# A change to a kernel

A Trainium2 kernel in raw Bass. Each change is traced through the code before it is run; then its result is given, and at the end why.

## The inputs

From the reference program:

~~~python
D_MODEL = 2048
BATCH = 1
SEQ = 256
DEPTH = 1
CONF_WIDTH = D_MODEL // 2
CONF_KERNEL = 31
SCONV_WIDTH = D_MODEL // 2
SCONV_KERNEL = 3
HEAD_DIM = 64
N_Q_HEADS = (D_MODEL // 2) // HEAD_DIM
N_KV_HEADS = 4
Q_WIDTH = N_Q_HEADS * HEAD_DIM
KV_WIDTH = N_KV_HEADS * HEAD_DIM
WINDOW = 128
BLOCK = 128
N_BRANCH = 3
D_FF = 4 * D_MODEL
RMS_EPS = 1e-6
LN_EPS = 1e-5
IN_SPLITS = (CONF_WIDTH, CONF_WIDTH,
             SCONV_WIDTH, SCONV_WIDTH, SCONV_WIDTH,
             Q_WIDTH, KV_WIDTH, KV_WIDTH,
             N_BRANCH * D_MODEL)
IN_WIDTH = sum(IN_SPLITS)
kernel_name = "hybrid_conformer_shortconv_swa_sink_block"
_drawn_inputs = setup_inputs
def setup_inputs(seed: int = 0) -> dict:
    key = jax.random.key(seed)
    ks = jax.random.split(key, 20)
    f32 = jnp.float32
    def nrm(k, shape, scale):
        return jax.random.normal(k, shape, f32) * scale
    return {
        "x": nrm(ks[0], (BATCH, SEQ, D_MODEL), 1.0),
        "norm_mix_g": 1.0 + nrm(ks[1], (DEPTH, D_MODEL), 0.02),
        "w_in": nrm(ks[2], (DEPTH, D_MODEL, IN_WIDTH), D_MODEL ** -0.5),
        "gate_b": nrm(ks[3], (DEPTH, N_BRANCH, D_MODEL), 0.02),
        "conf_dw": nrm(ks[4], (DEPTH, CONF_KERNEL, CONF_WIDTH), CONF_KERNEL ** -0.5),
        "conf_ln_g": 1.0 + nrm(ks[5], (DEPTH, CONF_WIDTH), 0.02),
        "conf_ln_b": nrm(ks[6], (DEPTH, CONF_WIDTH), 0.02),
        "w_conf_out": nrm(ks[7], (DEPTH, CONF_WIDTH, D_MODEL), CONF_WIDTH ** -0.5),
        "sconv_w": nrm(ks[8], (DEPTH, SCONV_KERNEL, SCONV_WIDTH), SCONV_KERNEL ** -0.5),
        "w_sconv_out": nrm(ks[9], (DEPTH, SCONV_WIDTH, D_MODEL), SCONV_WIDTH ** -0.5),
        "sinks": nrm(ks[10], (DEPTH, N_Q_HEADS), 0.5),
        "w_attn_out": nrm(ks[11], (DEPTH, Q_WIDTH, D_MODEL), Q_WIDTH ** -0.5),
        "w_mix_out": nrm(ks[12], (DEPTH, D_MODEL, D_MODEL), D_MODEL ** -0.5),
        "norm_ffn_g": 1.0 + nrm(ks[13], (DEPTH, D_MODEL), 0.02),
        "w_up": nrm(ks[14], (DEPTH, D_MODEL, D_FF), D_MODEL ** -0.5),
        "w_down": nrm(ks[15], (DEPTH, D_FF, D_MODEL), D_FF ** -0.5),
        "final_g": 1.0 + nrm(ks[16], (D_MODEL,), 0.02),
    }
def setup_inputs(seed=0):
    import zlib
    import numpy as np
    out = dict(_drawn_inputs(seed))
    spreads = {}
    factors = {'norm_mix_g': 2.852,
     'gate_b': 8.0,
     'conf_ln_g': 60.392,
     'conf_ln_b': 64.0,
     'sinks': 64.0,
     'norm_ffn_g': 11.644,
     'final_g': 8.469}
    for name, (base, spread) in spreads.items():
        noise = np.random.default_rng([zlib.crc32(name.encode()), seed]).standard_normal(out[name].shape)
        drawn = base * np.exp(spread * noise) if base else spread * noise
        out[name] = __import__('jax').numpy.asarray(drawn.astype(out[name].dtype))
    for name, factor in factors.items():
        out[name] = (out[name] * factor).astype(out[name].dtype)
    return out
~~~

## The kernel

This version passes the check below. Parts that the changes do not touch are left out, as marked.

~~~python
import concourse.bass as bass
from concourse import mybir
from contextlib import ExitStack
F32 = mybir.dt.float32
F32R = mybir.dt.float32r
ACT = mybir.ActivationFunctionType
ALU = mybir.AluOpType
AX = mybir.AxisListType
P = 128
D = 2048
SEQ = 256
FF = 4 * D
NT = D // P
W2 = D // 2
HT = W2 // P
TAPS = 31
TAPS3 = 3
HD = 64
HEADS = W2 // HD
KVH = 4
KVW = KVH * HD
BLK = 128
SC = 3 * BLK
# ... lines 24 to 26 left out
COLS = 256
KT = 4
ROWS = KT * P
RING = 4
LOOKAHEAD = 3
KFULL = D // ROWS
DCOLS = 512
DKT = KT * COLS // DCOLS
DROWS = DKT * P
KDOWN = D // DROWS
# ... lines 37 to 40 left out
C_G = 6 * W2 + 2 * KVW
# ... lines 42 to 46 left out
        self.name, self.trips, self.slab0, self.group0 = name, trips, slab0, group0
# ... lines 48 to 53 left out
def plan():
    rows = [("glu", 4, [KFULL] * 2), ("short", 4, [KFULL] * 3), ("kv", 1, [KFULL] * 2),
# ... lines 56 to 59 left out
    for name, trips, groups in rows:
        ph = phases[name] = Phase(name, trips, groups, s, g)
        s, g = s + trips * ph.nslabs, g + trips * ph.ngroups
    for name, trips, groups in (("up", 4, [KFULL] * 2), ("down", NBLK // 2, [KDOWN] * 2)):
        ph = phases[name] = Phase(name, trips, groups, s, g)
        s, g = s + trips * ph.nslabs, g + trips * ph.ngroups
    return phases
PH = plan()
TOKEN_ROWS = ("B", "C", "A", "mix", "down")
BRANCH = {"A": 0, "B": 1, "C": 2}
ORDER = {"B": 0, "C": 1, "A": 2}
CHUNKS = FF // D
# ... lines 72 to 95 stand in the diff
CONV_B = dict(enumerate([1, 1, 2, 1, 0, 2, 2, 1, 1, 1, 2, 1]))
AT = {"scores": (2, 4), "top": (2, 4), "exp": ((3, 3), (6, 6)), "norm": (4, 7), "transpose": (6, 9),
      "copy": (6, 9), "values": (8, 11), "out": 10}
TAPS_SHORT, TAPS_B = sum(CONV_SHORT.values()), sum(CONV_B.values())
assert TAPS_SHORT + TAPS_B == TAPS
MIX_T = 2
X_PARTS = ((0, 256), (256, 512), (512, 1024), (1024, 1536), (1536, 2048))
# ... lines 103 to 132 left out
def slab_of(ph, c, t, k):
    return ph.slab0 + k + t * ph.nslabs + c * CHUNK_SLABS
def group_of(ph, c, t, n):
    return ph.group0 + n + t * ph.ngroups + c * CHUNK_GROUPS
def copies(ph, c, t, n):
    return group_of(ph, 0, t, n) + 1 if ph.name != "up" else PH["B"].group0 + n + (t + c * ph.trips) * ph.ngroups + 1
def build(nc, x, norm_mix_g, w_in, gate_b, conf_dw, conf_ln_g, conf_ln_b, w_conf_out, sconv_w,
# ... lines 140 to 143 left out
    with ctx:
        def sb(name, shape, dt=F32):
            return ctx.enter_context(nc.sbuf_tensor(name, shape, dt))
        def sem(name):
            return ctx.enter_context(nc.semaphore(name))
# ... lines 149 to 151 left out
        y_tok = sb("y_tok", [P, 2, D])
        h_hl = sb("h_hl", [P, NT, 2, SEQ], F32R)
        z_ba = sb("z_ba", [P, HT, 2, SEQ], F32R)
        merged = sb("merged", [P, NT, SEQ])
# ... lines 156 to 160 left out
        def view(name, whole, offset, shape, dt=F32):
            return nc.alloc_sbuf_tensor_at(name, shape, dt, offset=nc.lookup_mloc(whole).addr + 4 * offset)
        z_c = view("z_c", region, 0, [P, HT, 2, SEQ], F32R)
        glu = view("glu", region, GLU_AT, [P, HT, PADL + SEQ])
        conv = view("conv", region, CONV_AT, [P, HT, SEQ])
        m_hl = view("m_hl", region, 0, [P, NT, 2, SEQ], F32R)
        dw_rows = view("dw_rows", region, 0, [TAPS, W2])
        rows_g = view("rows_g", region, W2, [NT, P])
        rows_a = view("rows_a", region, W2 + P, [PR_A, P])
        rows_b = view("rows_b", region, W2 + 2 * P, [PR_B, P])
        x_square = view("x_square", merged, 0, [P, W2])
        x_square2 = view("x_square2", merged, W2, [P, W2])
        yg_tok = view("yg_tok", h_hl, 0, [P, 2, D])
        gf_row = view("gf_row", h_hl, 2 * D, [P, D])
        y_square = view("y_square", h_hl, 3 * D, [P, DCOLS])
        w_forms = view("w_forms", merged, 0, [P, 2, 4, DCOLS], F32R)
        a_forms = view("a_forms", z_ba, 0, [P, 4, 2, 4, P], F32R)
        merged_tok = view("merged_tok", merged, 0, [P, 2, D])
        square = view("square", z_ba, D, [P, DCOLS])
        q_t = sb("q_t", [P, HT, SEQ])
        w_sums = view("w_sums", q_t, 0, [P, 4, DCOLS])
        k_dup = sb("k_dup", [P, KVH, SEQ])
        v_tok = sb("v_tok", [P, 2, KVW])
        pair = [sb(f"pair{i}", [P, 2, SEQ]) for i in range(3)]
        wide_gate = sb("wide_gate", [P, 2, DCOLS])
        second = view("second", wide_gate, 0, [P, 2, SEQ])
        gate = view("gate", wide_gate, DCOLS, [P, 2, SEQ])
        p_part = view("p_part", wide_gate, DCOLS, [P, DCOLS])
        gated = sb("gated", [P, 2, (TAPS3 - 1) + SEQ])
        bias_row = view("bias_row", gated, 0, [P, DCOLS])
        product = view("product", pair[0], 0, [P, DCOLS])
        probs = sb("probs", [P, 2, 2, SC])
        probs_t = sb("probs_t", [P, 2, SC])
        q_now = sb("q_now", [P, 2, SEQ])
        k_now = sb("k_now", [P, 1, SEQ])
        v_now = sb("v_now", [P, 2, HD])
        mask = sb("mask", [P, SC])
        ident = sb("ident", [P, P])
        ones = sb("ones", [P, P])
        rstd = sb("rstd", [P, SEQ])
        stat = sb("stat", [P, SEQ])
        par = sb("par", [P, 512])
        sinkb = sb("sinkb", [P, HEADS])
        top = sb("top", [P, 2, 2, 2])
        neg_top = sb("neg_top", [P, 2, 2, 2])
        sink_d = sb("sink_d", [P, 2, 2, 2])
        sink_e = sb("sink_e", [P, 2, 2, 2])
# ... lines 208 to 212 left out
        acc = ctx.enter_context(nc.psum_tensor("acc", [P, 8, 512], F32))
        aux = [acc[:, 4 + i, :] for i in range(4)]
        raw_full = [sem(f"raw_full{i}") for i in range(RING)]
        hi_done, lo_done, slab_used = sem("hi_done"), sem("lo_done"), sem("slab_used")
        half_copied, half_sum, evac_done = sem("half_copied"), sem("half_sum"), sem("evac_done")
        zeroed, consts, par_t, par_ok = sem("zeroed"), sem("consts"), sem("par_t"), sem("par_ok")
        warm, rows_g_in, rows_in = sem("warm"), sem("rows_g_in"), sem("rows_in")
        x_in = [sem(f"x_in{i}") for i in range(5)]
        x_t, x_hi, h_lo, x_sq, x_sq2 = sem("x_t"), sem("x_hi"), sem("h_lo"), sem("x_sq"), sem("x_sq2")
        sum1, var1, root1, inv1, diag1, stat1, rstd1 = (sem(n) for n in (
            "sum1", "var1", "root1", "inv1", "diag1", "stat1", "rstd1"))
        glu_sig, glu_done, gated_done, short_step, z_b_f, z_b_hi, z_b_lo = (sem(n) for n in (
            "glu_sig", "glu_done", "gated_done", "short_step", "z_b_f", "z_b_hi", "z_b_lo"))
        conv_a, conv_b, conv_c = sem("conv_a"), sem("conv_b"), sem("conv_c")
        k_in, v_t, v_copied = sem("k_in"), sem("v_t"), sem("v_copied")
        q_ready, v_ready, s_ready, masked, top_step, exp_done, norm_step, t_ready, t_copied, o_ready, o_step = (
            sem(n) for n in ("q_ready", "v_ready", "s_ready", "masked", "top_step", "exp_done", "norm_step",
                             "t_ready", "t_copied", "o_ready", "o_step"))
        ln_v, ln_pe, ln_act = sem("ln_v"), sem("ln_pe"), sem("ln_act")
        bias_in, gate_sig, m_sum, m_t, m_hi, m_lo = (sem(n) for n in (
            "bias_in", "gate_sig", "m_sum", "m_t", "m_hi", "m_lo"))
        r_t, r_hi, r_sq, r_lo = sem("r_t"), sem("r_hi"), sem("r_sq"), sem("r_lo")
        sum2, var2, root2, inv2, diag2, stat2, rstd2 = (sem(n) for n in (
            "sum2", "var2", "root2", "inv2", "diag2", "stat2", "rstd2"))
# ... lines 237 to 243 stand in the diff
        scaled = [sem(f"scaled{i}") for i in range(4)]
        block = ctx.enter_context(nc.Block())
        def both(t2):
            return t2[:, None, :].to_broadcast((P, 2, SEQ))
        def both512(row):
            return row[:, None, :].to_broadcast((P, 2, DCOLS))
        def wide_rows(slab):
            return slab.rearrange("p (k b) n -> p k (b n)", k=DKT)
        def x_turned(i):
            return (aux[0], aux[1], aux[2], acc[:, 2, :], acc[:, 3, :])[i % 5]
# ... lines 254 to 265 left out
        def _(sp):
            def load_x(i):
                cols = slice(*X_PARTS[i])
                sp.dma_start(y_tok[:, :, cols], x[0][:, cols].rearrange("(b p) n -> p b n", p=P)).then_inc(x_in[i], 16)
            def load_slab(ph, c, t, k):
                n, i, _ = order_of(ph, c, t)[k]
                s = slab_of(ph, c, t, k)
                if ph.name in ("B", "C", "A"):
                    b = BRANCH[ph.name]
                    col = t * DCOLS
                    if n:
                        w = (w_conf_out, w_sconv_out, w_attn_out)[b]
                    else:
                        w, col = w_in, col + (C_G + b * D)
                    row = i * DROWS
                else:
                    w, starts = {"glu": (w_in, (C_AVAL, C_AGATE)), "short": (w_in, (C_C, C_BH, C_B)),
                                 "kv": (w_in, (C_K, C_V)), "q": (w_in, (C_Q, C_Q + COLS)),
                                 "mix": (w_mix_out, (0, DCOLS)), "up": (w_up, (0, COLS)),
                                 "down": (w_down, (0, DCOLS))}[ph.name]
                    step = DCOLS * 2 if ph.name in ("mix", "down") else COLS * (1 if ph.name in ("glu", "short") else 2)
                    col = t * step + starts[n]
                    row = i * (DROWS if ph.name in ("mix", "down") else ROWS)
                    if ph.name == "up":
# ... lines 290 to 299 stand in the diff
                else:
                    sp.dma_start(w_raw[:, k % RING], w[bass.ds(row, ROWS), bass.ds(col, COLS)]
                                 .rearrange("(a p) n -> p a n", p=P)).then_inc(raw_full[k % RING], 16)
            def trip(ph, c, t):
                if ph == "v tokens":
                    return
                for k in range(ph.nslabs):
                    if ph.name == "glu" and isinstance(t, int) and t == 0:
# ... lines 308 to 311 left out
                    if ph.name == "q" and k == 2 and t == 0:
                        sp.wait_ge(evac_done, PH["kv"].group0 + 1)
# ... lines 314 to 320 left out
                    if ph.name == "down" and isinstance(c, int) and c == CHUNKS - 1 and t == 0 and k == 8:
                        sp.wait_ge(slab_used, slab_of(ph, c, 0, 0))
# ... lines 323 to 326 left out
            def rows(dst, src, done):
                sp.dma_start(dst, src).then_inc(done, 16)
# ... lines 329 to 340 left out
            for i in range(4):
                b, cols = i // 2, slice((i % 2) * W2, (i % 2 + 1) * W2)
                sp.wait_ge(scaled[i], 1)
                sp.dma_start(out[0][b * P:(b + 1) * P, cols], yg_tok[:, b, cols]).then_inc(stored, 16)
            sp.wait_ge(stored, 64)
        @block.gpsimd
        def _(pool):
# ... lines 348 to 350 left out
            pool.affine_select(out=ident[:, :], in_=ident[:, :], compare_op=ALU.not_equal, fill=1.0, base=0,
# ... lines 352 to 354 left out
            for lo in (0, 2 * BLK):
                pool.affine_select(out=mask[:, lo:lo + BLK], in_=mask[:, lo:lo + BLK], compare_op=ALU.is_ge,
                                   fill=MASKED, base=0, pattern=[[-1, BLK]], channel_multiplier=1).then_inc(consts, 1)
            pool.affine_select(out=mask[:, BLK:2 * BLK], in_=mask[:, BLK:2 * BLK], compare_op=ALU.is_ge,
                               fill=MASKED, base=-1, pattern=[[1, BLK]], channel_multiplier=-1).then_inc(consts, 1)
            def forms_first(ph, c, t, k):
# ... lines 361 to 367 stand in the diff
                pool.tensor_tensor(w_sums[:, T1:T3 + 1, :], wide_rows(w_raw[:, y]), left, ALU.subtract).then_inc(t_raw, 1)
            def forms_second(ph, c, t, k):
# ... lines 370 to 383 stand in the diff
            trip(PH["down"], 0, 0)
            with pool.Fori(1, PH["down"].trips) as t:
                trip(PH["down"], 0, t)
            with pool.Fori(1, CHUNKS - 1) as c:
                with pool.Fori(0, PH["down"].trips) as t:
                    trip(PH["down"], c, t)
            for t in range(PH["down"].trips):
                trip(PH["down"], CHUNKS - 1, t)
        @block.scalar
        def _(act):
            def hi(ph, c, t, k):
# ... lines 395 to 398 left out
                act.wait_ge(raw_full[ahead % RING], raw_count(ph, c, t, ahead))
                if not (isinstance(s, int) and s == 0):
                    act.wait_ge(slab_used, s)
                q = ahead % RING
                if ahead - 1 in quads(ph, c, t):
                    act.activation(half_rows(w_hi[:, q], 1), half_rows(w_raw[:, q], 1), ACT.Copy).then_inc(hi_done, 1)
                else:
                    act.activation(w_hi[:, q], w_raw[:, q], ACT.Copy).then_inc(hi_done, 1)
            def forms_hi(ph, c, t, k):
                if k + 2 in quads(ph, c, t):
                    act.wait_ge(t_raw, quad_of(ph, c, t, k + 2) * 2 + 1)
                    act.activation(w_forms[:, 0, 0:2, :], w_sums[:, 0:2, :], ACT.Copy).then_inc(t_hi, 1)
                if k + 1 in quads(ph, c, t):
                    act.wait_ge(t_raw, quad_of(ph, c, t, k + 1) * 2 + 2)
                    act.activation(w_forms[:, 0, 2:4, :], w_sums[:, 2:4, :], ACT.Copy).then_inc(t_hi, 1)
            def first_product(ph, c, t, k):
                if not (isinstance(c, int) and c == 0 and isinstance(t, int) and t == 0):
                    act.wait_ge(p_sum, P_SUMS * pair_of(c, t))
                act.wait_ge(slab_used, slab_of(ph, c, t, k))
                act.activation(p_part[:, :], acc[:, P_BANK["P1"], :], ACT.Copy).then_inc(p_one, 1)
            def y_squares(j, waits):
                for b in range(2):
                    act.wait_ge(*waits[b])
                    if j or b:
                        act.wait_ge(y_sq, 2 * j + b)
                    act.activation(y_square[:, :], y_tok[:, b, j * DCOLS:(j + 1) * DCOLS], ACT.Square,
                                   accum_out=part_sq[:, 1, b, j:j + 1]).then_inc(y_sq, 1)
                    if j == NBLK - 1:
                        act.wait_ge(var3, b + 1)
                        act.activation(tok_stat[:, 1, b:b + 1], tok_stat[:, 0, b:b + 1], ACT.Sqrt).then_inc(root3, 1)
# ... lines 429 to 434 left out
            def x_squares(m):
                b, cols = m % 2, slice(m // 2 * W2, (m // 2 + 1) * W2)
# ... lines 437 to 442 left out
            def prologue(s):
                act.wait_ge(raw_full[s], 16)
                act.activation(w_hi[:, s], w_raw[:, s], ACT.Copy).then_inc(hi_done, 1)
# ... lines 446 to 500 left out
            def trip(ph, c, t):
                if ph == "v tokens":
                    return
                for k in range(ph.nslabs):
# ... lines 505 to 530 left out
                    if ends and ph.name not in TOKEN_ROWS:
                        act.wait_ge(slab_used, slab_of(ph, c, t, k) + 1)
                        if not (isinstance(g, int) and g == 0):
                            act.wait_ge(half_sum, g)
                        b = bank(ph, n)
                        act.activation(second[:, :, :], acc[:, b:b + 2, SEQ:], ACT.Copy).then_inc(half_copied, 1)
                    if ph.name == "glu":
                        if ends and n == 1:
                            act.wait_ge(evac_done, g + 1)
                            act.activation(gate[:, :, :], pair[1][:, :, :], ACT.Sigmoid).then_inc(glu_sig, 1)
                    if ph.name == "short" and ends and n == 2:
                        act.wait_ge(z_b_f, t + 1)
                        act.activation(z_ba[:, bass.ds(t * 2, 2), 0, :], pair[2][:, :, :], ACT.Copy).then_inc(z_b_hi, 1)
# ... lines 544 to 554 left out
                    if ph.name == "mix" and ends:
                        j = t * 2 + n
                        act.wait_ge(half_sum, g + 1)
                        act.wait_ge(evac_done, g + 1)
# ... lines 559 to 563 left out
                    if ph.name == "up":
# ... lines 565 to 567 left out
                            act.activation(mix_stat[:, 2, :], mix_stat[:, 1, :], ACT.Sqrt).then_inc(root2, 1)
                        if ends:
                            j = t * 2 + n
                            act.wait_ge(hid_f, c * 8 + j + 1)
                            act.activation(m_hl[:, bass.ds(j * 2, 2), 0, :], pair[n][:, :, :], ACT.Copy).then_inc(hid_hi, 1)
                            if n:
                                act.wait_ge(f_raw, c * 8 + t * 2 + 2)
# ... lines 575 to 583 stand in the diff
            act.wait_ge(rstd3, 2)
            act.wait_ge(y_gain, 2 * NBLK)
            act.activation(yg_tok[:, 1, 0:W2], yg_tok[:, 1, 0:W2], ACT.Copy, scale=tok_stat[:, 2, 1:2]).then_inc(scaled[2], 1)
        @block.vector
        def _(dve):
            def lo(ph, c, t, k):
                s = slab_of(ph, c, t, k)
                if isinstance(s, int) and s + LOOKAHEAD >= TOTAL:
                    return
                q = (k + LOOKAHEAD) % RING
                dve.wait_ge(hi_done, s + (LOOKAHEAD + 1))
                if k + LOOKAHEAD - 1 in quads(ph, c, t):
                    dve.tensor_tensor(half_rows(w_lo[:, q], 1), half_rows(w_raw[:, q], 1),
                                      half_rows(w_hi[:, q], 1).bitcast(F32), ALU.subtract).then_inc(lo_done, 1)
                else:
                    dve.tensor_tensor(w_lo[:, q], w_raw[:, q], w_hi[:, q].bitcast(F32), ALU.subtract).then_inc(lo_done, 1)
            def forms_lo(ph, c, t, k, part):
                dve.wait_ge(t_hi, quad_of(ph, c, t, k) * 2 + part + 1)
# ... lines 602 to 637 stand in the diff
                form = [pair[2][:, f // 2, f % 2 * P:(f % 2 + 1) * P] for f in range(4)]
                base = c * 8 + t * 2
                if not (isinstance(c, int) and c == 0 and isinstance(t, int) and t == 0):
                    dve.wait_ge(f_lo, c * 4 + t)
                dve.tensor_tensor(form[S1], third, fourth, ALU.add).then_inc(f_one, 1)
                dve.tensor_tensor(form[S3], first, third, ALU.subtract).then_inc(f_raw, 1)
                dve.wait_ge(f_one, base + 1)
                dve.tensor_tensor(form[S2], form[S1], first, ALU.subtract).then_inc(f_one, 1)
                dve.wait_ge(f_one, base + 2)
                dve.tensor_tensor(form[S4], second_k, form[S2], ALU.subtract).then_inc(f_raw, 1)
            def a_forms_lo(c, t):
                dve.wait_ge(f_hi, c * 4 + t + 1)
                flat = [a_forms[:, bass.ds(t, 1), h, :, :].rearrange("p o f n -> p (o f n)") for h in range(2)]
                dve.tensor_tensor(flat[1], pair[2][:, :, :].rearrange("p e n -> p (e n)"), flat[0].bitcast(F32),
                                  ALU.subtract).then_inc(f_lo, 1)
            def gains(j):
                cols = slice(j * DCOLS, (j + 1) * DCOLS)
                dve.wait_ge(gf_in, 16)
                for b in range(2):
                    dve.tensor_tensor(yg_tok[:, b, cols], y_tok[:, b, cols], gf_row[:, cols], ALU.mult).then_inc(y_gain, 1)
            def prologue(s):
                dve.wait_ge(hi_done, s + 1)
                dve.tensor_tensor(w_lo[:, s], w_raw[:, s], w_hi[:, s].bitcast(F32), ALU.subtract).then_inc(lo_done, 1)
# ... lines 661 to 800 left out
            def final_block(s, g, at):
                cols = slice(D - DCOLS, D)
                def add(b, done):
                    dve.tensor_tensor(y_tok[:, b, cols], acc[:, at + b, :], y_tok[:, b, cols], ALU.add).then_inc(done, 1)
                def gain(b, done):
                    dve.wait_ge(done, g + 1)
                    dve.tensor_tensor(yg_tok[:, b, cols], y_tok[:, b, cols], gf_row[:, cols], ALU.mult).then_inc(y_gain, 1)
# ... lines 808 to 823 left out
                dve.wait_ge(slab_used, s + 1)
# ... lines 825 to 836 left out
            def trip(ph, c, t):
                if ph == "v tokens":
                    dve.wait_ge(v_t, 1)
                    dve.tensor_copy(v_tok[:, :, :].rearrange("p b n -> p (b n)"), aux[2][:, :]).then_inc(v_copied, 1)
                    return
                for k in range(ph.nslabs):
                    if ph.name == "B":
# ... lines 844 to 846 left out
                        if k == 0:
                            dve.wait_ge(v_copied, 1)
                            dve.wait_ge(consts, 5)
                            dve.tensor_copy(v_now[:, :, :], v_tok[:, :, bass.ds(t * HD, HD)]).then_inc(v_ready, 1)
                        taps_b(t, k, 0)
                    if ph.name == "glu" and isinstance(t, int) and t == 0 and k == 4:
                        dve.wait_ge(root1, 1)
# ... lines 854 to 863 stand in the diff
                    if k + 1 in quads(ph, c, t):
                        forms_lo(ph, c, t, k + 1, 1)
# ... lines 866 to 881 stand in the diff
                                dve.wait_ge(x_in[i], 16)
                            dve.tensor_tensor(x_square2[:, :], y_tok[:, 1, W2:], y_tok[:, 1, W2:], ALU.mult).then_inc(x_sq2, 1)
                            dve.wait_ge(x_sq2, 1)
                            dve.reduce_sum(part_sq[:, 0, 1, 1:2], x_square2[:, :], AX.X).then_inc(x_sq2, 1)
                        if k == 3:
                            dve.wait_ge(x_sq, 3)
# ... lines 888 to 906 left out
                    if ph.name == "up" and isinstance(c, int) and c == 0 and isinstance(t, int) and t == 0:
# ... lines 908 to 918 left out
                        if k == 3:
                            dve.wait_ge(stat2, 1)
                            dve.tensor_copy(rstd[:, :], acc[:, 0, 0:SEQ]).then_inc(rstd2, 1)
                            dve.wait_ge(rstd2, 1)
                    if ph.name == "short":
# ... lines 924 to 926 left out
                        first = sum(CONV_SHORT[m] for m in range(k))
# ... lines 928 to 999 left out
                    elif ph.name in BRANCH:
                        cols = bass.ds(t * DCOLS, DCOLS)
# ... lines 1002 to 1030 left out
                    else:
                        j = t * 2 + n
                        cols = bass.ds(j * DCOLS, DCOLS)
# ... lines 1034 to 1036 left out
                        if ph.name == "down":
                            dve.wait_ge(half_sum, g + 1)
                            dve.wait_ge(evac_done, g + 1)
# ... lines 1040 to 1042 left out
        def _(pe):
            def products(ph, c, t, k, act_hl):
                n, i, size = ph.slabs[k]
                s, g, q = slab_of(ph, c, t, k), group_of(ph, c, t, n), k % RING
                pe.wait_ge(lo_done, s + 1)
                if i == 0 and not (isinstance(g, int) and g < 2):
                    pe.wait_ge(evac_done, g - 1)
                b = bank(ph, n)
                for a in range(KT):
# ... lines 1052 to 1055 left out
                    first, final = kt == 0, kt == size * KT - 1
# ... lines 1057 to 1060 left out
                    if first:
                        for m in range(2):
                            pe.matmul(*wide[m], start=True, stop=False)
                        for m in range(2):
                            last = pe.matmul(*narrow[m], start=False, stop=False)
                    else:
                        for m in range(2):
                            pe.matmul(*narrow[m], start=False, stop=False)
                        for m in range(2):
                            last = pe.matmul(*wide[m], start=False, stop=final)
                last.then_inc(slab_used, 1)
            def products_as(ph, c, t, k, act_hl):
                n, i, size = order_of(ph, c, t)[k]
                s, g, q = slab_of(ph, c, t, k), group_of(ph, c, t, n), k % RING
                pe.wait_ge(lo_done, s + 1)
                if i == 0:
                    pe.wait_ge(evac_done, g - 1)
                b = bank(ph, n)
                hi, lo = wide_rows(w_hi[:, q]), wide_rows(w_lo[:, q])
                order = [(a, m) for a in range(DKT) for m in range(2)]
                closing = isinstance(s, int) and s == TOTAL - 1
                if closing:
                    order.sort(key=lambda am: am[1])
                for a, m in order:
# ... lines 1085 to 1091 stand in the diff
                    last = pe.matmul(acc[:, b + m, :], h_l, hi[:, a, :], start=False, stop=final)
                    if closing and final and m == 0:
                        last.then_inc(half_ready, 1)
                last.then_inc(slab_used, 1)
# ... lines 1096 to 1102 stand in the diff
                def form(f):
                    return [a_forms[:, i // 2, h, f, :] for h in range(2)]
                def loaded(slot, a):
                    return half_rows(w_hi[:, slot], a), half_rows(w_lo[:, slot], a)
                def summed(f):
                    return w_forms[:, 0, f, :], w_forms[:, 1, f, :]
                def product(at, rows, columns, start, stop):
# ... lines 1110 to 1148 stand in the diff
                pe.wait_ge(src_done, value)
                pe.matmul(aux[2][:, 0:SEQ], ones[:, :], stat[:, :], start=True, stop=True).then_inc(done, 1)
            pe.wait_ge(consts, 2)
            pe.wait_ge(rows_g_in, 16)
            transposed(aux[3][:, PR_G1:PR_G1 + NT], rows_g[:, :]).then_inc(par_t, 1)
            for _ in range(WARM):
                pe.matmul(acc[:, 0, 0:P], ones[:, :], ident[:, :], start=True, stop=True)
            def transpose_x(i):
# ... lines 1157 to 1160 left out
                for e in range(2):
                    for b in range(2):
                        last = transposed(x_turned(i)[:, e * SEQ + b * P:e * SEQ + (b + 1) * P],
                                          y_tok[:, b, (2 * i + e) * P:(2 * i + e + 1) * P])
                last.then_inc(x_t, 1)
# ... lines 1166 to 1171 left out
            def parameters():
# ... lines 1173 to 1175 left out
                for j in range(HT):
                    at = PR_DW + j * TAPS
                    last = transposed(aux[3][:, at:at + TAPS], dw_rows[:, j * P:(j + 1) * P])
                last.then_inc(par_t, 1)
            def scores(t, p):
# ... lines 1181 to 1185 left out
                for b, cols in ((0, slice(0, BLK)), (1, slice(BLK, SC))):
                    for e in range(2):
                        part = slice(e * HD, (e + 1) * HD)
                        last = pe.matmul(aux[e][:, cols], q_now[part, p, b * BLK:(b + 1) * BLK],
                                         k_now[part, 0, 0:(b + 1) * BLK],
                                         start=True, stop=True)
                last.then_inc(s_ready, 1)
            def transposes(t, p):
                pe.wait_ge(norm_step, t * 12 + 6 * p + 6)
                for e in range(2):
                    for b in range(3):
                        cols = slice(b * BLK, (b + 1) * BLK)
                        last = transposed(aux[2 + e][:, cols], probs[:, p, e, cols])
                last.then_inc(t_ready, 1)
            def values(t, p):
# ... lines 1201 to 1203 left out
                for b, block in ((0, 0), (0, 1), (1, 1)):
                    for e in range(2):
                        keys = (b + block) * BLK
                        last = pe.matmul(aux[p][e * HD:(e + 1) * HD, block * BLK:(block + 1) * BLK], v_now[:, b, :],
# ... lines 1208 to 1210 left out
            def trip(ph, c, t):
                if ph == "v tokens":
                    pe.wait_ge(evac_done, PH["kv"].group0 + 2)
                    for b in range(2):
                        for e in range(2):
                            last = transposed(aux[2][:, b * KVW + e * P:b * KVW + (e + 1) * P],
# ... lines 1217 to 1281 left out
            def transpose_merged(j):
# ... lines 1283 to 1285 left out
                for m in range(4):
                    tile = 4 * j + m
                    for b in range(2):
                        last = transposed(mix_t(tile)[:, b * P:(b + 1) * P], merged_tok[:, b, tile * P:(tile + 1) * P])
                    if m % 2:
                        last.then_inc(m_t, 1)
            def transpose_mix(j):
# ... lines 1293 to 1295 left out
                for m in range(4):
                    tile = 4 * j + m
                    for b in range(2):
                        last = transposed(mix_t(tile)[:, b * P:(b + 1) * P], y_tok[:, b, tile * P:(tile + 1) * P])
# ... lines 1300 to 1321 left out
~~~

## The check

Each version is built for the chip and then run in the instruction-level simulator with its race detector on. The run must end, and the outputs must be finite and agree with the reference within bounds. A version can fail by a data race, a semaphore race, a deadlock, NaN or inf, wrong values, a read of memory that it has not written, or a refusal by the build. The simulator fills memory that was never written with NaN and refuses most reads of bytes that still belong to an earlier tile. The race detector takes semaphore waits and drains, with what follows from them, as order. Queue order serves between TensorE's matmuls and transposes, except in the row-tile case below; on another engine it does not order a compute instruction's write after an earlier compute instruction's read, whatever the distance. It also counts as data races, when nothing orders them, two engines on one PSUM bank and 32-partition quadrant, reads included; two matmuls from different row tiles of one tiling mode into one bank and quadrant; and two Pool instructions in which different Q7 cores both read or both write the same 16 partitions, the cores being counted from each operand's start partition. A wait on an engine's compute instruction covers its earlier compute instructions. Most reads of SBUF or PSUM bytes last written under another tensor's name are refused, padding included.

## Change 1, to the kernel above

~~~diff
--- before.py
+++ after.py
@@ -72,24 +72,25 @@
 CHUNK_SLABS = sum(PH[name].trips * PH[name].nslabs for name in ("up", "down"))
 CHUNK_GROUPS = sum(PH[name].trips * PH[name].ngroups for name in ("up", "down"))
 TOTAL = PH["up"].slab0 + CHUNKS * CHUNK_SLABS
-PAIR = [(0, 0), (0, 1), (1, 0), (1, 1), (0, 2), (1, 2), (0, 3), (1, 3), (0, 4), (1, 4), (0, 5), (1, 5)]
-PAIR_ENDS = {False: [(0, 6), (1, 6), (0, 7), (1, 7)], True: [(0, 6), (0, 7), (1, 6), (1, 7)]}
+ROWS_FIRST = [(0, 0), (0, 2), (1, 0), (1, 2), (0, 1), (1, 1), (0, 3), (1, 3), (0, 4), (1, 4), (0, 5), (1, 5)]
+ROWS_LAST = {False: [(0, 7), (1, 7), (0, 6), (1, 6)], True: [(0, 6), (0, 7), (1, 6), (1, 7)]}
 P_BANK = {"P1": 0, "P6": 1, "P7": 2, "P5": 3}
 T1, T3, T2, T4 = range(4)
 S1, S2, S3, S4 = range(4)
 P_SUMS = 5
+PAIR_QUADS = 4
 def last_trip(ph, c, t):
     return ph.name == "down" and isinstance(c, int) and c == CHUNKS - 1 and isinstance(t, int) and t == ph.trips - 1
 def order_of(ph, c, t):
     if ph.name != "down":
         return ph.slabs
-    return [(n, i, KDOWN) for n, i in PAIR + PAIR_ENDS[last_trip(ph, c, t)]]
+    return [(n, i, KDOWN) for n, i in ROWS_FIRST + ROWS_LAST[last_trip(ph, c, t)]]
 def quads(ph, c, t):
     if ph.name != "down":
         return ()
-    return (10,) if last_trip(ph, c, t) else (6, 10, 14)
+    return (4, 6, 10) if last_trip(ph, c, t) else (4, 6, 10, 12)
 def quad_of(ph, c, t, k):
-    return c * (3 * PH["down"].trips) + t * 3 + quads(ph, c, t).index(k)
+    return c * (4 * PH["down"].trips) + t * 4 + quads(ph, c, t).index(k)
 def pair_of(c, t):
     return c * PH["down"].trips + t
 CONV_SHORT = dict(enumerate([2, 2, 2, 1, 2, 2, 2, 0, 1, 1, 1, 0]))
@@ -237,7 +238,7 @@
         hid_f, hid_hi, hid_lo = sem("hid_f"), sem("hid_hi"), sem("hid_lo")
         f_one, f_raw, f_hi, f_lo = sem("f_one"), sem("f_raw"), sem("f_hi"), sem("f_lo")
         t_raw, t_two, t_hi, t_lo = sem("t_raw"), sem("t_two"), sem("t_hi"), sem("t_lo")
-        c_full, p_one, p_sum, p_last = sem("c_full"), sem("p_one"), sem("p_sum"), sem("p_last")
+        p_one, p_sum, p_last = sem("p_one"), sem("p_sum"), sem("p_last")
         gf_in, y_sq, y_gain = sem("gf_in"), sem("y_sq"), sem("y_gain")
         sum3, var3, root3, rstd3, stored = (sem(n) for n in ("sum3", "var3", "root3", "rstd3", "stored"))
         half_ready = sem("half_ready")
@@ -290,10 +291,16 @@
                         col = c * D + col
                     if ph.name == "down":
                         row = c * D + row
+                if ph.name in ("up", "down"):
+                    summed = c * (2 * PAIR_QUADS * PH["down"].trips) + (t * (2 * PAIR_QUADS) if ph.name == "down" else 0)
+                    held = [x for x in quads(ph, c, t) if k - RING in (x, x + 1)]
+                    if held:
+                        sp.wait_ge(t_raw, quad_of(ph, c, t, held[0]) * 2 + 2)
+                    elif k < 2 and not (isinstance(summed, int) and summed == 0):
+                        sp.wait_ge(t_raw, summed)
                 shared = ph.name == "B"
-                late = k - RING in quads(ph, c, t) or ph.name in ("up", "down") and k == 2
                 if not (isinstance(s, int) and s < RING or shared and k == KDOWN):
-                    sp.wait_ge(lo_done, s + (shared and k == KDOWN - 1) + late - (RING - 1))
+                    sp.wait_ge(lo_done, s + (shared and k == KDOWN - 1) - (RING - 1))
                 if ph.name in TOKEN_ROWS:
                     sp.dma_start(wide_rows(w_raw[:, k % RING]), w[bass.ds(row, DROWS), bass.ds(col, DCOLS)]
                                  .rearrange("(a p) n -> p a n", p=P)).then_inc(raw_full[k % RING], 16)
@@ -361,7 +368,7 @@
                 x, y = k % RING, (k + 1) % RING
                 quad = quad_of(ph, c, t, k)
                 if not (isinstance(quad, int) and quad == 0):
-                    pool.wait_ge(t_lo, quad * 2)
+                    pool.wait_ge(t_lo, quad * 2 - 1)
                 pool.wait_ge(raw_full[x], raw_count(ph, c, t, k))
                 pool.wait_ge(raw_full[y], raw_count(ph, c, t, k + 1))
                 left = w_raw[:, x:x + 2, 0:2, :].rearrange("p s k b -> p s (k b)")
@@ -370,14 +377,14 @@
                 x, y = k % RING, (k + 1) % RING
                 quad = quad_of(ph, c, t, k)
                 pool.wait_ge(t_raw, quad * 2 + 1)
+                if not (isinstance(quad, int) and quad == 0):
+                    pool.wait_ge(t_lo, quad * 2)
                 pool.tensor_tensor(w_sums[:, T2, :], half_rows(w_raw[:, y], 1), w_sums[:, T1, :],
                                   ALU.subtract).then_inc(t_two, 1)
                 pool.wait_ge(t_two, quad + 1)
                 pool.tensor_tensor(w_sums[:, T4, :], half_rows(w_raw[:, x], 1), w_sums[:, T2, :],
                                   ALU.subtract).then_inc(t_raw, 1)
             def trip(ph, c, t):
-                if ph == "v tokens":
-                    return
                 for k in quads(ph, c, t):
                     forms_first(ph, c, t, k)
                     forms_second(ph, c, t, k)
@@ -575,9 +582,8 @@
                                 act.activation(a_forms[:, bass.ds(t, 1), 0, :, :].rearrange("p o f n -> p (o f n)"),
                                                pair[2][:, :, :].rearrange("p e n -> p (e n)"), ACT.Copy).then_inc(f_hi, 1)
                     if last_trip(ph, c, t):
-                        if k == 3:
-                            for j in range(2):
-                                y_squares(j, [(p_sum, P_SUMS * pair_of(c, t))] * 2)
+                        if k in (3, 8):
+                            y_squares(k // 8, [(p_sum, P_SUMS * pair_of(c, t))] * 2)
                         if ends:
                             y_squares(2 * t + n, [(half_sum, g + 1), (evac_done, g + 1)])
             walk(act, trip)
@@ -602,36 +608,38 @@
                 two = slice(0, 2) if part == 0 else slice(2, 4)
                 dve.tensor_tensor(w_forms[:, 1, two, :], w_sums[:, two, :], w_forms[:, 0, two, :].bitcast(F32),
                                   ALU.subtract).then_inc(t_lo, 1)
-            def token_sums(c, t, s):
-                base = P_SUMS * pair_of(c, t)
-                g = group_of(PH["down"], c, t, 0)
-                last = last_trip(PH["down"], c, t)
+            def products_in(c, t, s):
+                g, last = group_of(PH["down"], c, t, 0), last_trip(PH["down"], c, t)
                 cols = [bass.ds(t * 2 * DCOLS + n * DCOLS, DCOLS) for n in range(2)]
-                rows2 = y_tok[:, 1, bass.ds(t * 2 * DCOLS, 2 * DCOLS)].rearrange("p (n w) -> p n w", n=2)
-                p6, p7, p5 = (acc[:, P_BANK[name], :] for name in ("P6", "P7", "P5"))
+                p6, p5 = (acc[:, P_BANK[name], :] for name in ("P6", "P5"))
                 read, count = (p_last, 1) if last else (half_sum, 2)
                 dve.wait_ge(p_one, pair_of(c, t) + 1)
                 dve.wait_ge(slab_used, s + 1)
-                if not last:
-                    dve.wait_ge(evac_done, g + 1)
                 dve.tensor_tensor(y_tok[:, 0, cols[0]], p_part[:, :], y_tok[:, 0, cols[0]], ALU.add).then_inc(read, count)
-                if not last:
-                    dve.wait_ge(evac_done, g + 2)
                 dve.tensor_tensor(y_tok[:, :, cols[1]], both512(p5), y_tok[:, :, cols[1]], ALU.add).then_inc(p_sum, 1)
                 dve.wait_ge(read, 1 if last else g + 2)
                 dve.tensor_tensor(p_part[:, :], p6, p_part[:, :], ALU.add).then_inc(p_sum, 1)
+            def products_on(c, t):
+                base, last = P_SUMS * pair_of(c, t), last_trip(PH["down"], c, t)
+                col = bass.ds(t * 2 * DCOLS + DCOLS, DCOLS)
+                rows2 = y_tok[:, 1, bass.ds(t * 2 * DCOLS, 2 * DCOLS)].rearrange("p (n w) -> p n w", n=2)
                 dve.wait_ge(p_sum, base + 2)
-                dve.tensor_tensor(y_tok[:, 0, cols[1]], p_part[:, :], y_tok[:, 0, cols[1]], ALU.add).then_inc(p_sum, 1)
+                if not last:
+                    dve.wait_ge(evac_done, group_of(PH["down"], c, t, 0) + 2)
+                dve.tensor_tensor(y_tok[:, 0, col], p_part[:, :], y_tok[:, 0, col], ALU.add).then_inc(p_sum, 1)
                 dve.wait_ge(p_sum, base + 3)
-                dve.tensor_tensor(p_part[:, :], p7, p_part[:, :], ALU.add).then_inc(p_sum, 1)
+                dve.tensor_tensor(p_part[:, :], acc[:, P_BANK["P7"], :], p_part[:, :], ALU.add).then_inc(p_sum, 1)
                 dve.wait_ge(p_sum, base + 4)
                 dve.tensor_tensor(rows2, both512(p_part[:, :]), rows2, ALU.add).then_inc(p_sum, 1)
-            def corner_sums(c, t):
-                for n in range(2):
-                    cols = bass.ds(t * 2 * DCOLS + n * DCOLS, DCOLS)
-                    dve.wait_ge(c_full, pair_of(c, t) * 2 + n + 1)
-                    dve.tensor_tensor(y_tok[:, :, cols], acc[:, 4 + 2 * n:6 + 2 * n, :], y_tok[:, :, cols],
-                                      ALU.add).then_inc(evac_done, 1)
+            def corner_sums(c, t, n, s):
+                cols = bass.ds(t * 2 * DCOLS + n * DCOLS, DCOLS)
+                if n:
+                    dve.wait_ge(p_sum, P_SUMS * pair_of(c, t) + 1)
+                else:
+                    dve.wait_ge(half_sum, group_of(PH["down"], c, t, 0) + 2)
+                dve.wait_ge(slab_used, s + 1)
+                dve.tensor_tensor(y_tok[:, :, cols], acc[:, 4 + 2 * n:6 + 2 * n, :], y_tok[:, :, cols],
+                                  ALU.add).then_inc(evac_done, 1)
             def a_sums(c, t):
                 first, second_k = (pair[1][:, e, 0:P] for e in range(2))
                 third, fourth = (pair[1][:, e, P:SEQ] for e in range(2))
@@ -854,10 +862,8 @@
                         dve.reciprocal(mix_stat[:, 3, :], mix_stat[:, 2, :]).then_inc(inv1, 1)
                         dve.wait_ge(inv1, 1)
                         spread_diagonal(diag1)
-                    if k + 2 in quads(ph, c, t):
-                        dve.wait_ge(t_raw, quad_of(ph, c, t, k + 2) * 2 + 2)
-                    if ph.name == "down" and k == 15 and not last_trip(ph, c, t):
-                        corner_sums(c, t)
+                    if ph.name == "down" and k == 14 and not last_trip(ph, c, t):
+                        corner_sums(c, t, 0, slab_of(ph, c, t, k))
                     lo(ph, c, t, k)
                     if k + 2 in quads(ph, c, t):
                         forms_lo(ph, c, t, k + 2, 0)
@@ -866,16 +872,19 @@
                     n, i, size = order_of(ph, c, t)[k]
                     s, g, ends = slab_of(ph, c, t, k), group_of(ph, c, t, n), i == size - 1
                     if ph.name == "down" and not last_trip(ph, c, t):
+                        if k == 13:
+                            products_in(c, t, s)
                         if k == 15:
-                            token_sums(c, t, s)
+                            corner_sums(c, t, 1, s)
+                            products_on(c, t)
                         continue
                     if last_trip(ph, c, t):
-                        if k == 4:
+                        if k in (7, 8):
                             dve.wait_ge(p_sum, P_SUMS * pair_of(c, t))
-                            gains(0)
-                            gains(1)
+                            gains(k - 7)
                         if k == 12:
-                            token_sums(c, t, slab_of(ph, c, t, 11))
+                            products_in(c, t, slab_of(ph, c, t, 11))
+                            products_on(c, t)
                     if ph.name == "glu" and isinstance(t, int) and t == 0:
                         if k == 1:
                             for i in (3, 4):
@@ -1085,7 +1094,7 @@
                     kt = i * DKT + a
                     first, final = kt == 0, kt == size * DKT - 1
                     if ph.name == "down" and not last_trip(ph, c, t):
-                        final = (n, i, a, m) == (1, KDOWN - 2, DKT - 1, 1)
+                        final = (i, a) == (KDOWN - 2, DKT - 1)
                     h_h, h_l = (act_hl[:, kt, h, m * P:(m + 1) * P] for h in range(2))
                     pe.matmul(acc[:, b + m, :], h_h, hi[:, a, :], start=first, stop=False)
                     pe.matmul(acc[:, b + m, :], h_h, lo[:, a, :], start=False, stop=False)
@@ -1096,7 +1105,6 @@
             def products_quad(ph, c, t, k):
                 s, i = slab_of(ph, c, t, k), order_of(ph, c, t)[k][1]
                 quad, first, final = quad_of(ph, c, t, k), k == quads(ph, c, t)[0], k == quads(ph, c, t)[-1]
-                closing = final and not last_trip(ph, c, t)
                 w_x, w_y = k % RING, (k + 1) % RING
                 def whole(b, kt):
                     return [m_hl[:, kt, h, b * P:(b + 1) * P] for h in range(2)]
@@ -1110,39 +1118,20 @@
                     pe.matmul(acc[:, at, :], rows[0], columns[0], start=start, stop=False)
                     pe.matmul(acc[:, at, :], rows[0], columns[1], start=False, stop=False)
                     return pe.matmul(acc[:, at, :], rows[1], columns[0], start=False, stop=stop)
-                def corner(name):
-                    if name == "P2":
-                        return product(4, whole(0, 2 * i + 1), loaded(w_x, 1), False, closing)
-                    if name == "P3":
-                        pe.wait_ge(lo_done, s + 2)
-                        pe.wait_ge(f_lo, c * 4 + i // 2 + 1)
-                        return product(6, form(S4), loaded(w_y, 1), False, closing)
-                    pe.wait_ge(t_lo, quad * 2 + 2)
-                    return product(5, whole(1, 2 * i + 1), summed(T4), False, closing)
-                def shared(name):
-                    if name == "P1":
-                        if first and not (isinstance(c, int) and c == 0 and isinstance(t, int) and t == 0):
-                            pe.wait_ge(p_sum, pair_of(c, t) * P_SUMS)
-                        return product(P_BANK[name], whole(0, 2 * i), loaded(w_x, 0), first, final)
-                    rows, f = {"P6": (S2, T2), "P7": (S3, T3), "P5": (S1, T1)}[name]
-                    pe.wait_ge(t_lo, quad * 2 + (2 if name == "P6" else 1))
-                    return product(P_BANK[name], form(rows), summed(f), first, final)
                 pe.wait_ge(lo_done, s + 1)
-                corner("P2")
-                if closing:
-                    corner("P4").then_inc(c_full, 1)
-                    corner("P3").then_inc(c_full, 1)
-                    shared("P1").then_inc(slab_used, 1)
-                    shared("P7")
-                    shared("P5")
-                    shared("P6").then_inc(slab_used, 1)
-                else:
-                    shared("P1").then_inc(slab_used, 1)
-                    corner("P3")
-                    shared("P7")
-                    shared("P5")
-                    shared("P6")
-                    corner("P4").then_inc(slab_used, 1)
+                product(4, whole(0, 2 * i + 1), loaded(w_x, 1), False, False)
+                if first and not (isinstance(c, int) and c == 0 and isinstance(t, int) and t == 0):
+                    pe.wait_ge(p_sum, pair_of(c, t) * P_SUMS)
+                product(P_BANK["P1"], whole(0, 2 * i), loaded(w_x, 0), first, final).then_inc(slab_used, 1)
+                pe.wait_ge(lo_done, s + 2)
+                pe.wait_ge(f_lo, c * 4 + i // 2 + 1)
+                product(6, form(S4), loaded(w_y, 1), False, False)
+                pe.wait_ge(t_lo, quad * 2 + 1)
+                product(P_BANK["P7"], form(S3), summed(T3), first, final)
+                product(P_BANK["P5"], form(S1), summed(T1), first, final)
+                pe.wait_ge(t_lo, quad * 2 + 2)
+                product(P_BANK["P6"], form(S2), summed(T2), first, final)
+                product(5, whole(1, 2 * i + 1), summed(T4), False, False).then_inc(slab_used, 1)
             def transposed(dst, src):
                 return pe.transpose(dst, src, ident[0:src.shape[0], 0:src.shape[0]])
             def sum_over_partitions(src_done, value, done):
~~~

### Trace

1. Hunks in order.
- Plan: `ROWS_FIRST`/`ROWS_LAST` reorder the down slabs. `quads` becomes (4, 6, 10, 12), or (4, 6, 10) on the last trip. `quad_of` uses stride 4.
- Semaphores: `c_full` is dropped.
- SP: loads wait on `t_raw` directly and `late` goes.
- Pool: `forms_first` waits `t_lo` at `quad * 2 - 1`; `forms_second` gains a wait at `quad * 2`. The "v tokens" return goes.
- ACT: `y_squares` splits over k = 3 and 8.
- DVE: `token_sums` becomes `products_in`/`products_on`. `corner_sums` runs per n. The `t_raw` wait before `lo` goes. `gains` moves to k = 7 and 8.
- PE: `final` changes, and `products_quad` has one order without closing corners. It touches banks 0 to 7, `w_forms` and `a_forms`.

2. Order and indices. k = 0..15 gives (0,0),(0,2),(1,0),(1,2),(0,1),(1,1),(0,3),(1,3),(0,4),(1,4),(0,5),(1,5),(0,7),(1,7),(0,6),(1,6).
- Quads at 4, 6, 10, 12 pair n = 0 and n = 1 of i = 1, 3, 5, 7, so `i // 2` is 0..3 and `a_forms` has four entries.
- An up trip t builds the forms from `pair[1]`, tiles 4t+2 and 4t+3. Those are `2*i` and `2*i+1` for i = 2t+1, so the indices agree.
- Ring slots x are 0, 2, 2, 0, so `w_raw[:, x:x + 2]` stays inside four slots.

3. Does each accumulation bank start before a quad adds to it? n = 0 starts at k = 0 and n = 1 at k = 2, both by `start=first`, and the first quad is k = 4. Banks 0 to 3 start with `first` in that quad. On normal trips the last writers of banks 4 to 7 are k = 14 and 15, where `(i, a) == (KDOWN - 2, DKT - 1)` stops them. This holds.

4. Can SP overwrite raw slabs that Pool still reads? Loads k = 8, 9 find x = 4 and wait `quad_of*2+2`; k = 10, 11 find x = 6; k = 14, 15 find x = 10. Quad 12's slots 0 and 1 are next loaded at k = 0, 1 of the following trip, which wait `summed`: 8 after trip 0, 16 at the next chunk's up phase. Four quads of two `t_raw` increments give exactly those values. The `lo_done` wait at s-3 still covers the DVE reads. Raw reuse is ordered.

5. `w_sums` is single-buffered. For quad q, `forms_first` writes T1, T3 after `t_lo` 2q-1, when the previous part 0 has been read by DVE. ACT's read is also covered, since `forms_lo` waits `t_hi`. T2, T4 wait `t_lo` 2q. Both reuses are closed.

6. `w_forms` is one buffer too: `view("w_forms", merged, 0, [P, 2, 4, DCOLS], F32R)` is 4096 words, all of `merged`. There is no second copy per quad. PE reads it in `products_quad`: `summed(T3)`, `summed(T1)` after `t_lo` 2q+1, then T2 and T4. Its end is marked by the second `slab_used` increment. The next quad's writers are `forms_hi` on ACT and `forms_lo` on DVE. What makes them wait for PE?

7. Old spacing: quad 6, then quad 10. ACT writes for quad 10 at k = 8. `hi` at k = 8 waits `slab_used` of `s`, so slabs 0..7 are used, quad 6 included. If `forms_hi` follows `hi`, the buffer is free. The spacing of four slabs supplied that order.

8. New spacing: c = 0, t = 0, S the phase's first down slab.
- At ACT k = 4, `k + 2` = 6 is a quad. `hi` has waited `slab_used` S+4, which covers slabs 0..3 only.
- Then `forms_hi` waits `t_raw` `1*2+1` = 3 and writes `w_forms[:, 0, 0:2, :]`.
- Quad 4 on PE consumes slabs 4 and 5. Its reads of T1 and T3 come before `slab_used` S+6.
- ACT's wait at S+4 says nothing about them. Even k = 5's wait at S+5 covers only P2 and P1.

9. Could `t_raw` 3 imply quad 4's matmuls? Pool's `forms_first` for quad 1 needs `t_lo` 1 and raw slabs 6 and 7. `t_lo` 1 is DVE's part 0 for quad 0, before PE reads. Slab 7's load waits `lo_done` S+4, meaning slabs 0..3 are split; slab 3's split is DVE's step k = 0, whose `hi_done` rests on ACT's `slab_used` S. Pool's own earlier work needs no result of quad 4's matmuls either. No path reaches quad 4's matmuls.

10. DVE repeats it: at k = 4 `forms_lo(ph, c, t, k + 2, 0)` waits only `t_hi` 3 and writes `w_forms[:, 1, 0:2, :]`, which the same P7 and P5 products read. `lo` waits `hi_done` S+8, resting on ACT's S+4. At k = 5 part 1 overwrites T2 and T4 while P6 and P4 may be outstanding. Engines are independent and ordered only by semaphores, as the Trainium skill's "Trainium Architecture — The Big Picture" says. The pair 10, 12 has the same gap, as does the last trip's 4, 6.

11. ACT's trip lines 505 to 530, where `forms_hi` is called, are left out. The visible wait functions give no order there: `first_product` waits `slab_used` at slab k's own index and concerns `p_part`. An unseen additional wait could close the gap, but the diff adds none.

12. Remaining sums. `products_in` at k = 13 waits `slab_used` S+14, after the whole quad at 12. It raises `half_sum` by 2 and `p_sum` by 1, then 1. `corner_sums(0)` at k = 14 waits `half_sum` g+2 and `slab_used` S+15. `corner_sums(1)` waits `p_sum` base+1 and S+16. `products_on` waits `evac_done` g+2, which both corner sums supply. Five `p_sum` increments match `P_SUMS`.

13. Deadlock. DVE k = 14 blocks on PE slab 14, whose low half was made at k = 11; slab 15's at k = 12. PE's `p_sum` wait at the next trip's k = 4 is met by `products_on` at k = 15. Pool's new `t_lo` waits refer to earlier quads. No cycle appears.

14. Weighing: the counts, banks and raw ring hold. Quads only two slabs apart share one `w_forms`, and its rewrite at k = 4 has no printed order after quad 4's matmul reads. It first arises in the first down trip, and a race detector would report it whatever the timing. Stale or mixed weights are a possible second symptom. Forecast: a data race on `w_forms` between ACT or DVE and TensorE.

Verdict before the run: it fails with a data race (chance of passing: 13 in 100).

### Result

The version failed with a data race.

~~~text
RaceCondition: Single-core race (core 0)
WRITE(w_forms_62) without proper synchronization with prior op READ(w_forms_62) which is PE instruction #4606, but this WRITE is only synchronized with PE instructions through #4591.
Prior Instruction I-10078 :  PE Matmult out=[dt.float32@acc_set+1536:[[4096, 128], [1, 512]]] in=[dt.float32r@w_forms_62_set:[[4096, 128], [1, 512]], dt.float32r@a_forms_63_set+512:[[4096, 128], [1, 128]]] start_tensor_calc=False stop_tensor_calc=False tile_size=(128, 128) tile_position=(0, 0) 
Current Instruction I-2865 : ACT Activation wait:S[t_raw]>=3 out=[dt.float32r@w_forms_62_set:[[4096, 128], [1, 1024]]] in=[dt.float32@w_sums_66_set:[[2048, 128], [1, 1024]], 0, 1, 0] func=ActivationFunctionType.Copy  update:S[t_hi]++1
~~~

## Trying a fix

Step 8 found it: I-2865 waits `t_raw` 3 and rewrites T1/T3, while PE #4606 is P5's last read (bank offset 1536, `a_forms` +512). ACT's order ends before the quad, at #4591. `forms_hi` must wait for the quad's second `slab_used`; DVE inherits that through `t_hi`.

~~~diff
--- before.py
+++ after.py
@@ -414,4 +414,6 @@
             def forms_hi(ph, c, t, k):
                 if k + 2 in quads(ph, c, t):
+                    if k in quads(ph, c, t):
+                        act.wait_ge(slab_used, slab_of(ph, c, t, k) + 2)
                     act.wait_ge(t_raw, quad_of(ph, c, t, k + 2) * 2 + 1)
                     act.activation(w_forms[:, 0, 0:2, :], w_sums[:, 0:2, :], ACT.Copy).then_inc(t_hi, 1)
~~~

At k = 4 and 10 the new wait covers all reads by the quad just consumed, so both halves of `w_forms` become safe on ACT and DVE. That quad needs ACT and DVE work only through k = 3 or 9, so no cycle should form. Quad 10 keeps its old four-slab spacing. The remaining risk is a second fault in the left-out trip lines or in the moved sums; a pass is the likelier outcome. Chance of passing: 84 in 100.

The patched version passed the check.

The run confirms the cause and that the added wait cures the fault (not run on a chip). For the pair at k = 10 and 12, and for DVE's writes through `t_hi`, the order follows from the same lines; no run tested either alone. The patch gives up an overlap: at k = 4 and 10, ACT's `forms_hi` and what follows it in ACT's queue wait until TensorE finishes the current quad. All of the change's lines stay. No other printed place needs mending.

## Why change 1 failed

A wait covers only the reads that come before the increment it counts. In the passing kernel quads 6, 10 and 14 lay four slabs apart, so `hi`'s own wait on `slab_used` already covered the earlier quad before `forms_hi` wrote.

The rule comes from the check. The Trainium skill's "Trainium Architecture — The Big Picture" says that engines synchronize only through semaphores, so a chip could multiply by overwritten weights (not run).

The trace in hindsight. Steps 8 to 10 decided it, and they hold. Recounted, one detail is false: step 1 has `products_quad` touch banks 0 to 7, but its printed products write banks 0 to 6 only, and bank 7 is left to `products_as`; nothing in the forecast rests on it.

Step 11 rested on left-out lines, the call of `forms_hi`; the result settles that no unseen wait closed the gap. Step 10's DVE rewrite, and the pair 10 and 12, are not named by the message; they follow from the same lines, and the patched version orders both. The counts of steps 4, 5, 12 and 13 stand unchanged in the patched version, which passed.

To carry over. When a change moves uses of a single-buffered operand closer together, recount which earlier read the writer's existing semaphore value covers; here a distance of four slabs was the only protection.
